# A change to a kernel

A Trainium2 kernel in Tile. Each change is traced through the code before it is run; then its result is given, and at the end why.

## The inputs

From the reference program:

~~~python
D_MODEL = 1024
BATCH = 1
SEQ = 2048
DEPTH = 1
CHUNK = 64
Q_BLOCK = 128
N_MEM = 256
EPS = 1e-6
FOX_HEADS = 8
FOX_HEAD_DIM = 64
FOX_WIDTH = FOX_HEADS * FOX_HEAD_DIM
GDN_HEADS = 4
GDN_HEAD_DIM = 128
GDN_WIDTH = GDN_HEADS * GDN_HEAD_DIM
CONV_K = 4
MEM_HEADS = 4
MEM_HEAD_DIM = 128
MEM_WIDTH = MEM_HEADS * MEM_HEAD_DIM
N_BRANCH = 3
BRANCH_WIDTH = 512
IN_SIZES = (FOX_WIDTH, FOX_WIDTH, FOX_WIDTH, FOX_HEADS, FOX_WIDTH,
            GDN_WIDTH, GDN_WIDTH, GDN_WIDTH, GDN_HEADS, GDN_HEADS, GDN_WIDTH,
            MEM_WIDTH, MEM_WIDTH,
            N_BRANCH * D_MODEL)
N_IN = sum(IN_SIZES)
kernel_name = 'hybrid_fox_gdn_memory_gated_merge'
_drawn_inputs = setup_inputs
def setup_inputs(seed: int = 0) -> dict:
    key = jax.random.key(seed)
    ks = jax.random.split(key, 16)
    f32 = jnp.float32
    x = jax.random.normal(ks[0], (BATCH, SEQ, D_MODEL), f32)
    mem = jax.random.normal(ks[1], (BATCH, N_MEM, D_MODEL), f32)
    norm_g = 1.0 + 0.02 * jax.random.normal(ks[2], (DEPTH, D_MODEL), f32)
    w_in = jax.random.normal(ks[3], (DEPTH, D_MODEL, N_IN), f32) * (D_MODEL ** -0.5)
    b_fg = 1.0 + 3.0 * jax.random.uniform(ks[4], (DEPTH, FOX_HEADS), f32)
    b_merge = 0.02 * jax.random.normal(ks[5], (DEPTH, N_BRANCH * D_MODEL), f32)
    conv_w = jax.random.normal(ks[6], (DEPTH, CONV_K, 3 * GDN_WIDTH), f32) * (CONV_K ** -0.5)
    a_log = jnp.log(jax.random.uniform(ks[7], (DEPTH, GDN_HEADS), f32, 1.0, 16.0))
    dt0 = jnp.exp(jax.random.uniform(ks[8], (DEPTH, GDN_HEADS), f32,
                                     float(np.log(1e-3)), float(np.log(1e-1))))
    dt_bias = dt0 + jnp.log(-jnp.expm1(-dt0))
    gdn_norm_g = 1.0 + 0.02 * jax.random.normal(ks[9], (DEPTH, GDN_HEAD_DIM), f32)
    mem_norm_g = 1.0 + 0.02 * jax.random.normal(ks[10], (DEPTH, D_MODEL), f32)
    w_mem_kv = jax.random.normal(ks[11], (DEPTH, D_MODEL, 2 * MEM_WIDTH), f32) * (D_MODEL ** -0.5)
    w_branch = jax.random.normal(ks[12], (DEPTH, N_BRANCH, BRANCH_WIDTH, D_MODEL), f32) * (BRANCH_WIDTH ** -0.5)
    w_out = jax.random.normal(ks[13], (DEPTH, D_MODEL, D_MODEL), f32) * (0.5 * D_MODEL ** -0.5)
    final_norm_g = 1.0 + 0.02 * jax.random.normal(ks[14], (D_MODEL,), f32)
    return {'x': x, 'mem': mem, 'norm_g': norm_g, 'w_in': w_in, 'b_fg': b_fg,
            'b_merge': b_merge, 'conv_w': conv_w, 'a_log': a_log, 'dt_bias': dt_bias,
            'gdn_norm_g': gdn_norm_g, 'mem_norm_g': mem_norm_g, 'w_mem_kv': w_mem_kv,
            'w_branch': w_branch, 'w_out': w_out, 'final_norm_g': final_norm_g}
def setup_inputs(seed=0):
    import zlib
    import numpy as np
    out = dict(_drawn_inputs(seed))
    spreads = {}
    factors = {'mem': 3.612,
     'norm_g': 8.0,
     'b_merge': 21.69,
     'gdn_norm_g': 64.0,
     'mem_norm_g': 8.0,
     'w_mem_kv': 3.419,
     'final_norm_g': 8.257}
    for name, (base, spread) in spreads.items():
        noise = np.random.default_rng([zlib.crc32(name.encode()), seed]).standard_normal(out[name].shape)
        drawn = base * np.exp(spread * noise) if base else spread * noise
        out[name] = __import__('jax').numpy.asarray(drawn.astype(out[name].dtype))
    for name, factor in factors.items():
        out[name] = (out[name] * factor).astype(out[name].dtype)
    return out
~~~

## The kernel

This version passes the check below. Parts that the changes do not touch are left out, as marked.

~~~python
import collections
import heapq
import itertools
from contextlib import ExitStack
import concourse.bass as bass
import concourse.tile as tile
from concourse import mybir
from concourse.masks import make_identity
from concourse._compat import with_exitstack
F32 = mybir.dt.float32
F32R = mybir.dt.float32r
BF16 = mybir.dt.bfloat16
AF = mybir.ActivationFunctionType
ALU = mybir.AluOpType
AX = mybir.AxisListType
PSUM = bass.MemoryType.PSUM
DRAM = bass.MemoryType.DRAM
P = 128
EPS = 1e-6
INF = float("inf")
class Plan:
    LAT = 0.35
    RATE = 320.0
    def __init__(self):
        self.t = {"act": 0.0, "dve": 0.0, "pool": 0.0}
        self.pe = 0.0
        self.sp = 0.0
        self.bus = 0.0
        self.parts = []
        self.events = []
        self.n = 0
    def at(self, t, fn):
        self.n += 1
        heapq.heappush(self.events, (t, self.n, fn))
    def op(self, eng, dur, after=0.0):
        start = max(self.t[eng], after)
        self.t[eng] = start + dur
        return start + dur + self.LAT
    def act(self, n, after=0.0):
        return self.op("act", 0.17 + 0.00085 * n, after)
    def dve(self, n, after=0.0):
        return self.op("dve", 0.15 + 0.00105 * n, after)
    def pool(self, n, after=0.0):
        return self.op("pool", 0.19 + 0.0022 * n, after)
    def dma(self, kb=0.0, after=0.0):
        start = max(self.pe, self.sp, after)
        self.sp = start + 0.45
        self.bus = max(self.bus, start) + kb / self.RATE
        return max(start + 3.0, self.bus + 2.5)
    def add(self, gen, first=False):
        part = [gen, None]
        try:
            part[1] = next(gen)
        except StopIteration:
            return
        self.parts.insert(0 if first else len(self.parts), part)
    def run(self, last):
        last = [last, next(last)]
        def when(part):
            w = part[1][0]
            return w() if callable(w) else w
        while self.parts or last or self.events:
            while self.events and self.events[0][0] <= self.pe:
                heapq.heappop(self.events)[2]()
            order = self.parts + ([last] if last else [])
            for part in order:
                if when(part) <= self.pe:
                    break
            else:
                self.pe = min([when(part) for part in order] + [e[0] for e in self.events[:1]], default=self.pe)
                if self.pe == INF:
                    raise RuntimeError("the parts wait for each other")
                continue
            self.pe += part[1][1]
            try:
                part[1] = part[0].send(self.pe + self.LAT)
            except StopIteration:
                if part is last:
                    last = None
                else:
                    self.parts.remove(part)
class Feed:
    def __init__(self, pl, n):
        self.pl, self.left, self.asked = pl, n, collections.deque()
    def ask(self, load, use):
        self.asked.append((load, use))
        self.pump()
    def pump(self):
        while self.asked and self.left:
            load, use = self.asked.popleft()
            self.left -= 1
            tile, t = load()
            self.pl.at(t, lambda: self.landed(use, tile))
    def landed(self, use, tile):
        use(tile)
        self.left += 1
        self.pump()
class Stores:
    def __init__(self, pl):
        self.pl, self.q = pl, collections.deque()
    def ask(self, t, fn, tile=True):
        self.q.append((fn, tile))
        self.pl.at(t, lambda: self.go(fn))
    def go(self, fn):
        while any(f is fn for f, _ in self.q):
            self.q.popleft()[0]()
    def leave(self, n):
        while sum(tile for _, tile in self.q) > n:
            self.q.popleft()[0]()
class Ring:
    def __init__(self, pool, tag, n):
        self.pool, self.tag, self.free, self.i = pool, tag, [0.0] * n, 0
    def when(self):
        return self.free[self.i % len(self.free)]
    def take(self, name):
        k = self.i % len(self.free)
        self.i += 1
        self.free[k] = INF
        t = self.pool.tile([P, 512], F32, tag=self.tag, name=name, bufs=len(self.free))
        return t, k
    def done(self, k, t):
        self.free[k] = t
class Banks:
    class User:
        def __init__(self, banks, limit):
            self.banks, self.limit, self.mine = banks, limit, {}
        def when(self):
            t = sorted(self.mine.values())
            return max(min(self.banks.free), t[-self.limit] if len(t) >= self.limit else 0.0)
        def take(self, name):
            b = self.banks
            k = b.free.index(min(b.free))
            for u in b.users:
                u.mine.pop(k, None)
            b.free[k] = self.mine[k] = INF
            return b.pool.tile([P, 512], F32, tag=f"{b.tag}{k}", name=name, bufs=1), k
        def done(self, k, t):
            self.banks.free[k] = self.mine[k] = t
    def __init__(self, pool, tag, n):
        self.pool, self.tag, self.free, self.users = pool, tag, [0.0] * n, []
    def user(self, limit):
        self.users.append(Banks.User(self, limit))
        return self.users[-1]
def later(*ws):
    return lambda: max(w() if callable(w) else w for w in ws)
def four(ps):
    return ps.rearrange("p (a b) -> p a b", a=4)
@with_exitstack
def tile_trunk(ctx, tc, x, mem, norm_g, w_in, w_v, w_lg, b_fg, b_mg, conv_w, a_log, dt_b,
               gdn_g, mem_g, w_kv, w_br, w_out, final_g, out):
    nc = tc.nc
    S, D = x.shape
    NM = mem.shape[0]
    KT = D // P
    NG = S // 512
    NCH = S // P
    CPS = min(8, NCH)
    NSET = NCH // CPS
    pl = Plan()
    const = ctx.enter_context(tc.tile_pool(name="const", bufs=1))
    dram = ctx.enter_context(tc.tile_pool(name="dram", bufs=1, space=DRAM))
    psd = ctx.enter_context(tc.tile_pool(name="psd", bufs=2, space=PSUM))
    rd = Ring(psd, "d", 2)
    def bc(ap, n):
        return ap.unsqueeze(2).to_broadcast([ap.shape[0], ap.shape[1], n])
    ident = const.tile([P, P], F32, name="ident")
    make_identity(nc, ident)
    m32 = const.tile([P, P], F32, name="m32")
# ... lines 169 to 171 left out
    gn_col = const.tile([P, 1], F32, name="gn_col")
    bmg = const.tile([P, 24], F32, name="bmg")
    cw = const.tile([P, 12, 4], F32, name="cw")
    def move(dst, src, kb=0.0, after=0.0):
        nc.sync.dma_start(dst, src)
        return pl.dma(kb, after)
    def load_consts():
        move(gn_col, gdn_g)
        move(bmg, b_mg)
        nc.vector.tensor_scalar(bmg, bmg, 0.5, None, ALU.mult)
        move(cw, conv_w)
    Gt = const.tile([P, NCH, 4], F32, name="Gt")
    Bt = const.tile([P, NCH, 4], F32, name="Bt")
    WQ = const.tile([P, NCH, 4], F32, name="WQ")
    EGL = const.tile([P, NCH, 4], F32, name="EGL")
    dqh = [dram.tile([P, 4, 512], F32, name=f"dqh{g}") for g in range(NG)]
    dql = [dram.tile([P, 4, 512], F32, name=f"dql{g}") for g in range(NG)]
    dkh = [dram.tile([P, 4, 512], F32, name=f"dkh{g}") for g in range(NG)]
    dkl = [dram.tile([P, 4, 512], F32, name=f"dkl{g}") for g in range(NG)]
    dv = [dram.tile([P, 8, 4, P], F32, name=f"dv{g}") for g in range(NG)]
    dza = [dram.tile([P, 4, 512], F32, name=f"dza{g}") for g in range(NG)]
    dzb = [dram.tile([P, 4, 512], F32, name=f"dzb{g}") for g in range(NG)]
    dzm = [dram.tile([P, 4, 512], F32, name=f"dzm{g}") for g in range(NG)]
    dgq = [dram.tile([P, 4, 12, P], F32, name=f"dgq{g}") for g in range(NG)]
    dgt = [dram.tile([P, 24, 512], F32, name=f"dgt{g}") for g in range(NG)]
    dya = [dram.tile([P, 4, 512], F32, name=f"dya{g}") for g in range(NG)]
    dyb = [dram.tile([P, 4, 2, 512], F32, name=f"dyb{g}") for g in range(NG)]
    dym = [dram.tile([P, 4, 2, 512], F32, name=f"dym{g}") for g in range(NG)]
    dpt = [[dram.tile([P, 8, 512], F32, name=f"dpt{n}_{g}") for g in range(NG)] for n in range(2)]
    dF = dram.tile([2, 8, S], F32, name="dF")
    dG = [dram.tile([4, 512], F32, name=f"dG{g}") for g in range(NG)]
    dkq = [dram.tile([P, 8, P], F32, name=f"dkq{c}") for c in range(NCH)]
    dau = [dram.tile([P, 4, 2, P], F32, name=f"dau{c}") for c in range(NCH)]
    dkv = [dram.tile([P, 8, P], F32, name=f"dkv{c}") for c in range(NCH)]
    dblk = [dram.tile([CPS * 16, 1024], F32, name=f"dblk{s}") for s in range(NSET)]
    dinv = [dram.tile([CPS * 16, 2, 1024], F32, name=f"dinv{s}") for s in range(NSET)]
    dL = [dram.tile([2, 512], F32, name=f"dL{n}") for n in range(8 * NG)]
    dR = [dram.tile([512], F32, name=f"dR{n}") for n in range(8 * NG)]
    AHEAD = 0.4
    def rsqrt(pool, dst, src, n, tag, after):
        yield after - AHEAD, 0.0
        s = pool.tile([P, n], F32, tag=tag + "s", name=tag + "s")
        nc.scalar.activation(s, src, AF.Sqrt)
        after = pl.op("act", 1.6, after)
        yield after - AHEAD, 0.0
        r = pool.tile([P, n], F32, tag=tag + "r", name=tag + "r")
        nc.vector.reciprocal(r, s)
        t = pool.tile([P, n], F32, tag=tag + "t", name=tag + "t")
        nc.vector.tensor_mul(t, r, r)
        nc.vector.tensor_mul(t, t, src)
        nc.vector.tensor_scalar(t, t, -0.5, 1.5, ALU.mult, ALU.add)
        nc.vector.tensor_mul(dst, r, t)
        return pl.op("dve", 0.9, after)
    HA = list(range((NG + 1) // 2))
    HB = list(range((NG + 1) // 2, NG))
    sA, sB, sW = ExitStack(), ExitStack(), ExitStack()
    wp = sW.enter_context(tc.tile_pool(name="wp", bufs=2, side="right"))
    hpB = sB.enter_context(tc.tile_pool(name="hpB", bufs=1, side="right"))
    hpA = sA.enter_context(tc.tile_pool(name="hpA", bufs=1, side="right"))
    hh = [(hpA if g in HA else hpB).tile([P, KT, 512], F32R, name=f"hh{g}") for g in range(NG)]
    hl = [(hpA if g in HA else hpB).tile([P, KT, 512], F32R, name=f"hl{g}") for g in range(NG)]
    ps1 = ExitStack()
    psw = ps1.enter_context(tc.tile_pool(name="psw", bufs=3, space=PSUM))
# ... lines 235 to 239 left out
    def load_x(pool, src, row, bufs):
        xt = pool.tile([P, D], F32, tag="xt", name="xt", bufs=bufs)
        return xt, move(xt, src[row: row + P, :], 512)
    def rms_transposed(pool, load, ntile, g_bc, hi, lo, col0, ring, batch, on_dve=(), parts=1):
        tend = 0.0
        for t0 in range(0, ntile, batch):
            ss = pool.tile([P, batch], F32, tag="ss", name="ss")
            xts = []
            t1 = 0.0
            for t in range(t0, t0 + batch):
                xt, td = load(t)
                acc = ss[:, t - t0:t - t0 + 1]
                if t in on_dve:
                    jk = pool.tile([P, D], F32, tag="jkv", name="jkv", bufs=1)
                    nc.vector.scalar_tensor_tensor(jk, xt, 1.0, xt, ALU.mult, ALU.mult, accum_out=acc)
                    t1 = pl.dve(D, td)
                else:
                    n = D // parts
                    sp = acc if parts == 1 else pool.tile([P, parts], F32, tag="sp", name="sp")
                    for q in range(parts):
                        jk = pool.tile([P, n], F32, tag="jk", name="jk", bufs=1)
# ... lines 261 to 263 left out
                    t1 = pl.act(D, td)
                xts.append(xt)
            nc.vector.tensor_scalar(ss, ss, 1.0 / D, EPS, ALU.mult, ALU.add)
            rs = pool.tile([P, batch], F32, tag="rs", name="rs")
# ... lines 268 to 286 left out
    def load_w(src, nm, eng_lo=None):
        kt = src.shape[1]
        cell = []
        def load():
            raw = wp.tile([P, kt, P], F32, tag="wraw", name=f"wr_{nm}")
            return raw, move(raw, src, kt * 64)
        def use(raw):
            hi = wp.tile([P, kt, P], F32R, tag="whi", name=f"wh_{nm}")
            nc.scalar.copy(hi, raw)
            lo = wp.tile([P, kt, P], F32R, tag="wlo", name=f"wl_{nm}")
            t = pl.act(kt * P, pl.pe)
            if eng_lo is None:
                nc.gpsimd.tensor_sub(lo, raw, hi.bitcast(F32))
                t = pl.pool(kt * P, t)
            else:
                eng_lo.tensor_sub(lo, raw, hi.bitcast(F32))
                t = pl.dve(kt * P, t)
            cell.extend((hi, lo, t))
        w_feed.ask(load, use)
        return cell
    def there(*cells):
        return lambda: max(c[2] if c else INF for c in cells)
    def mm3k(ps, wh, wl, xh, xl, k):
        kt = wh.shape[1]
        nc.tensor.matmul(ps, wh[:, k, :], xh[:, k, :], start=(k == 0), stop=False)
        nc.tensor.matmul(ps, wh[:, k, :], xl[:, k, :], start=False, stop=False)
        nc.tensor.matmul(ps, wl[:, k, :], xh[:, k, :], start=False, stop=(k == kt - 1))
    outs = Stores(pl)
    def ev_tile(nm):
        outs.leave(2)
        return wp.tile([P, 512], F32, tag="ev", name=nm, bufs=3)
    def ev_v(g, a, ps):
        full = hpA.tile([P, 544], F32, tag="xb", name="vf", bufs=2)
# ... lines 320 to 330 left out
    def ev_split(dh, dl, i):
        def f(g, ps):
            th = ev_tile("evh").bitcast(F32R)
            nc.scalar.copy(th, ps)
            e = pl.act(512, pl.pe)
            outs.ask(e, lambda: move(dh[g][:, i, :], th.bitcast(F32), 256))
            tl = ev_tile("evl").bitcast(F32R)
            nc.vector.tensor_sub(tl, ps, th.bitcast(F32))
            e = pl.dve(512, e)
            outs.ask(e, lambda: move(dl[g][:, i, :], tl.bitcast(F32), 256))
            return e
        return f
    def ev_silu2(dst, i):
        def f(g, ps):
            t = ev_tile("evt")
            nc.scalar.activation(t, ps, AF.Tanh, scale=0.5)
            nc.vector.scalar_tensor_tensor(t, t, 1.0, ps, ALU.add, ALU.mult)
            e = pl.dve(512, pl.act(512, pl.pe))
            outs.ask(e, lambda: move(dst[g][:, i, :], t, 256))
            return e
        return f
    def ev_gate(i):
        def f(g, ps):
            t = ev_tile("evg")
            nc.scalar.activation(t, ps, AF.Tanh, bias=bmg[:, i:i + 1], scale=0.5)
            e = pl.act(512, pl.pe)
            outs.ask(e, lambda: move(dgt[g][:, i, :], t, 256))
            return e
        return f
    def ev_conv(i, wi):
        prev = [None]
        def f(g, ps):
            xb = hpA.tile([P, 544], F32, tag="xb", name="xb", bufs=2)
# ... lines 364 to 378 left out
        return f
    def ev_silu(dst, i):
        def f(g, ps):
            t = ev_tile("evs")
            nc.scalar.activation(t, ps, AF.Silu)
            e = pl.act(512, pl.pe)
            outs.ask(e, lambda: move(dst[g][:, i, :], t, 256))
            return e
        return f
    def part_norm():
        with tc.tile_pool(name="p0", bufs=2) as p0:
            warm = p0.tile([P, 1], F32, name="warm", bufs=1)
            nc.vector.memset(warm, 1.0)
            nc.scalar.activation(warm, warm, AF.Sqrt)
            g_bc = p0.tile([P, D], F32, name="g_bc", bufs=1)
# ... lines 394 to 407 left out
    def part_logits():
        with tc.tile_pool(name="lg", bufs=1) as lg:
            wraw = lg.tile([P, KT, 16], F32, name="lgraw")
            move(wraw, w_lg, 64)
            wlh = lg.tile([P, KT, P], F32R, name="wlh")
# ... lines 413 to 417 left out
            bias = lg.tile([64, 1], F32, name="lgb")
            coef = lg.tile([64, 1], F32, name="lgc")
            sgn = lg.tile([64, 1], F32, name="lgs")
# ... lines 421 to 429 left out
            rmask = lg.tile([64, 512], F32, name="rmask")
            nc.vector.memset(rmask, 1.0)
            nc.vector.memset(rmask[:, ::P], 0.0)
            loc = lg.tile([64, S], F32, name="loc")
            t0 = pl.op("dve", 3.0, pl.dma()) + 3.0
            for g in range(NG):
# ... lines 436 to 444 left out
                z = lg.tile([64, 512], F32, tag="z", name="z", bufs=2)
# ... lines 446 to 448 left out
                sg = lg.tile([64, 512], F32, tag="sg", name="sg", bufs=2)
                nc.scalar.activation(sg, z, AF.Sigmoid)
                nc.vector.tensor_scalar(z, z, bias, sgn, ALU.add, ALU.mult)
                e = lg.tile([64, 512], F32, tag="e", name="e")
                nc.vector.scalar_tensor_tensor(e, z, -1.0, z, ALU.mult, ALU.min)
                nc.scalar.activation(e, e, AF.Exp)
                p1 = lg.tile([64, 512], F32, tag="p1", name="p1")
                nc.vector.tensor_scalar(p1, e, 1.0, None, ALU.add)
                l1 = lg.tile([64, 512], F32, tag="l1", name="l1")
# ... lines 458 to 477 left out
            tot = lg.tile([8, NCH + 1], F32, name="tot")
            nc.vector.memset(tot, 0.0)
            nc.vector.tensor_copy(tot[:, 1:NCH + 1], loc[0:8, P - 1::P])
            car = lg.tile([8, NCH + 1], F32, name="car")
            one = lg.tile([8, NCH + 1], F32, name="one")
            nc.vector.memset(one, 1.0)
            nc.vector.tensor_tensor_scan(car, one, tot, 0.0, ALU.mult, ALU.add)
            for g in range(NG):
                F = loc[0:8, g * 512:(g + 1) * 512]
# ... lines 487 to 489 left out
                Fh = lg.tile([8, 512], F32R, tag="Fh", name="Fh")
                nc.vector.tensor_copy(Fh, F)
                Fl = lg.tile([8, 512], F32R, tag="Fl", name="Fl")
# ... lines 493 to 497 left out
    NT = NM // P
    msc = float(P) ** -0.5
    mem_s = {"left": 4 * NG, "kv": 0, "q": 0, "pr": 0, "y": 0, "PT": 0, "nready": INF, "ready": INF}
    def split(hi, lo, src, n, after):
        nc.scalar.copy(hi, src)
        nc.vector.tensor_sub(lo, src, hi.bitcast(F32))
        return pl.dve(n, pl.act(n, after))
    def part_memory():
        mks = ExitStack()
        mkv = mks.enter_context(tc.tile_pool(name="mkv", bufs=1))
        for nm in ("mkh", "mkl"):
            mem_s[nm] = mkv.tile([P, 4, NM], F32R, name=nm)
        for nm in ("mvh", "mvl"):
            mem_s[nm] = mkv.tile([P, NT, 4, P], F32R, name=nm)
        with tc.tile_pool(name="mn", bufs=1) as mn:
            mnh = mn.tile([P, KT, NM], F32R, name="mnh")
            mnl = mn.tile([P, KT, NM], F32R, name="mnl")
            g_bc = mn.tile([P, D], F32, name="mg_bc")
# ... lines 516 to 521 left out
        with tc.tile_pool(name="mm", bufs=2) as mp:
# ... lines 523 to 525 left out
    def ev_kv(j):
        def f(g, ps):
            if j < 4:
                e = split(mem_s["mkh"][:, j, :], mem_s["mkl"][:, j, :], ps[:, 0:NM], NM, pl.pe)
                mem_s["kv"] += 1
                return e
            vt = mem_s["mn"].tile([P, NM], F32, tag="vt", name="vt")
            nc.scalar.copy(vt, ps[:, 0:NM])
            e = pl.act(NM, pl.pe)
            pl.add(part_vt(j, vt, e))
            return e
        return f
    def part_vt(j, vt, t2):
        yield later(t2, rc.when), 0.22
        pt, kb = rc.take("ptkv")
        for t in range(NT):
            nc.tensor.transpose(pt[:, t * P:(t + 1) * P], vt[:, t * P:(t + 1) * P], ident)
        rc.done(kb, split(mem_s["mvh"][:, :, j - 4, :], mem_s["mvl"][:, :, j - 4, :],
                          pt[:, 0:NM].rearrange("p (t n) -> p t n", t=NT), NM, pl.pe))
        mem_s["kv"] += 1
    def ev_mem(h):
        def f(g, ps):
            mp = mem_s["mp"]
            qh = mp.tile([P, 512], F32R, tag="mqh", name="mqh")
            ql = mp.tile([P, 512], F32R, tag="mql", name="mql")
            e = split(qh, ql, ps, 512, pl.pe)
            pl.add(part_mem_attn(mem_s["q"], g, h, qh, ql, e))
            mem_s["q"] += 1
            return e
        return f
    def part_mem_attn(n, g, h, qh, ql, tq):
        mp, mkh, mkl, mvh, mvl = (mem_s[n] for n in ("mp", "mkh", "mkl", "mvh", "mvl"))
        yield (lambda: 0.0 if mem_s["pr"] == n and mem_s["y"] >= n - 1 else INF), 0.0
        zm = mp.tile([P, 512], F32, tag="zm", name="zm")
        move(zm, dzm[g][:, h, :], 256)
        prs = []
        for t2 in range(2):
# ... lines 563 to 570 left out
            st = mp.tile([P, 4, 2], F32, tag="mst", name="mst")
# ... lines 572 to 574 left out
            pr = mp.tile([P, 2, NM], F32, tag="pr", name="pr")
# ... lines 576 to 584 left out
        for t2 in range(2):
            pr, t1 = prs[t2]
            yield later(t1, rc.when, lambda: 0.0 if mem_s["PT"] == n else INF), 0.44
            if t2 == 0:
                PTh = mp.tile([P, NT, 512], F32R, tag="PTh", name="PTh", bufs=1)
                PTl = mp.tile([P, NT, 512], F32R, tag="PTl", name="PTl", bufs=1)
# ... lines 591 to 600 left out
        po, kb = rc.take("pom")
# ... lines 602 to 610 left out
        yh = mp.tile([P, 512], F32, tag="yh", name="yh", bufs=1)
# ... lines 612 to 620 left out
    def part_gdn_a():
        with tc.tile_pool(name="ga", bufs=2) as ga:
            nxt = {}
            def load_chunk(c):
                g, cc = divmod(c, 4)
                kqv = ga.tile([P, 12, P], F32, tag="kqv", name="kqv")
                move(kqv, dgq[g][:, cc], 768)
                Gb = ga.tile([P, 4, P], F32, tag="Gb", name="Gb")
                nxt[c] = kqv, Gb, move(Gb, dG[g][:, cc * P:(cc + 1) * P].partition_broadcast(P), 256) + 1.0
            for c in range(NCH):
# ... lines 631 to 637 left out
                gam = ga.tile([P, 4, P], F32, tag="gam", name="gam")
# ... lines 639 to 641 left out
                sm = ga.tile([P, 8, 4], F32, tag="sm", name="sm")
                ssk, ssq, cs, rin, kds, nt, tp = (sm[:, i, :] for i in range(7))
                jk = ga.tile([P, P], F32, tag="gjk", name="gjk")
                KV = ga.tile([P, 8, P], F32, tag="KV", name="KV")
# ... lines 646 to 692 left out
                AU = ga.tile([P, 4, 2, P], F32, tag="AU", name="AU")
# ... lines 694 to 707 left out
                eG = ga.tile([P, 4, P], F32, tag="eG", name="eG")
# ... lines 709 to 721 left out
    def load_wv(pool):
        v_s["w"] = hi, lo = [pool.tile([P, KT, 512], F32R, name=n) for n in ("wvh", "wvl")]
        def piece(i):
            k = slice(2 * i, 2 * i + 2)
            def load():
                raw = wp.tile([P, 2, 512], F32, tag="wraw", name="wr_v")
                return raw, move(raw, w_v[:, k, :], 512)
            def use(raw):
                nc.scalar.copy(hi[:, k], raw)
                nc.gpsimd.tensor_sub(lo[:, k], raw, hi[:, k].bitcast(F32))
                t = pl.pool(1024, pl.act(1024, pl.pe))
                v_s["left"] -= 1
                if not v_s["left"]:
                    v_s["ready"] = t
            w_feed.ask(load, use)
        for i in range(KT // 2):
            piece(i)
    def values_if(ready, must):
        if v_s["done"] or not must and not ready():
            return
        for g in range(NG):
# ... lines 743 to 756 left out
    def part_gdn_inv():
        with tc.tile_pool(name="gi", bufs=1) as gi:
            load_wv(gi)
            NB = CPS * 16
            for s in range(NSET):
                E = gi.tile([NB, 32, 32], F32, tag="bk", name="bk")
# ... lines 763 to 766 left out
                tmp = gi.tile([NB, 32, 32], F32, tag="tmp", name="tmp")
                for i in range(1, 32):
                    yield t1 - AHEAD, 0.0
                    nc.vector.tensor_tensor(tmp[:, 0:i, 0:i], E[:, 0:i, 0:i],
                                            E[:, 0:i, i].unsqueeze(1).to_broadcast([NB, i, i]), ALU.mult)
                    nc.vector.tensor_reduce(E[:, 0:i, i], tmp[:, 0:i, 0:i], AX.X, ALU.add, negate=True)
                    t1 = pl.op("dve", 0.5 + 0.0033 * i * i, t1 - pl.LAT)
                yield t1 - AHEAD, 0.0
                nc.vector.tensor_copy(tmp, E.rearrange("p j i -> p i j"))
                t1 = pl.dve(1024, t1)
                yield t1 + 2.0, 0.0
                move(dinv[s][:, 0], E.rearrange("p j i -> p (j i)"), 512)
                t1 = move(dinv[s][:, 1], tmp.rearrange("p j i -> p (j i)"), 512)
            yield t1 + 1.0, 0.0
            yield (lambda: 0.0 if v_s["done"] else INF), 0.0
    def part_gdn_b():
        gbs = ExitStack()
        gb = gbs.enter_context(tc.tile_pool(name="gb", bufs=1))
        dd = gb.tile([P, 2, 4, P], F32, name="dd")
        nc.gpsimd.memset(dd, 0.0)
        St0 = gb.tile([P, 4, P], F32, tag="St", name="St0", bufs=2)
        nc.gpsimd.memset(St0, 0.0)
        inv = {}
        st = {"S": St0, "lev": 0, "chain": 0, "out": 0}
        def tmp(nm, tag, n):
            return gb.tile([P, 4, P], F32, tag=tag, name=nm, bufs=n)
        def levels():
            for c in range(NCH):
                s, c8 = divmod(c, CPS)
                yield (lambda: 0.0 if st["chain"] >= c - 1 else INF), 0.0
                U = tmp("U", "U", 2)
                move(U, dau[c][:, :, 0, :], 256)
# ... lines 799 to 804 left out
                yield t1, 0.0
                U32 = tmp("U32", "lv", 2)
                nc.gpsimd.tensor_tensor(U32, U, m32.unsqueeze(1).to_broadcast([P, 4, P]), ALU.mult)
                t1 = pl.pool(512, t1)
# ... lines 809 to 811 left out
                for h in range(4):
                    nc.tensor.matmul(pB[:, h], U32[:, h], dd[:, 1, h], start=True, stop=True)
                Bs = tmp("Bs", "lv", 2)
                nc.scalar.copy(Bs, pB)
                t1 = pl.act(512, pl.pe + pl.LAT)
# ... lines 817 to 822 left out
                E = tmp("E", "E", 2)
# ... lines 824 to 831 left out
                ET = gb.tile([64, 4, 64], F32, tag="ET", name="ET")
# ... lines 833 to 840 left out
                B2 = gb.tile([P, 4, 64], F32, tag="B2", name="B2")
# ... lines 842 to 853 left out
        def chain():
            yield pl.pe + 2.0, 0.0
            for c in range(NCH):
                g, cc = divmod(c, 4)
                yield (lambda: 0.0 if st["out"] >= c - 1 else INF), 0.0
                KQ = gb.tile([P, 8, P], F32, tag="KQ", name="KQ")
                move(KQ, dkq[c], 512)
                KV = gb.tile([P, 8, P], F32, tag="KV2", name="KV2")
                move(KV, dkv[c], 512)
                Aq = tmp("Aq", "Aq", 1)
                td = move(Aq, dau[c][:, :, 1, :], 256)
                zb = tmp("zb", "zb", 1)
                move(zb, dzb[g][:, :, cc * P:(cc + 1) * P], 256)
                St = st["S"]
                yield later(td, lambda: inv[c][1] - 1.5 if c in inv else INF, rc.when), 0.88
                E, te = inv[c]
# ... lines 870 to 873 left out
                X = tmp("X", "ch", 3)
                nc.vector.tensor_tensor(X, KV[:, 4:8], pZ, ALU.subtract)
                t1 = pl.dve(512, pl.pe + pl.LAT)
                rc.done(kb, t1)
                Se = tmp("Se", "ch", 3)
                nc.gpsimd.tensor_tensor(Se, St, bc(EGL[:, c, :], P), ALU.mult)
                ts = pl.pool(512, pl.pe)
# ... lines 881 to 885 left out
                Y = tmp("Y", "ch", 3)
# ... lines 887 to 892 left out
                for h in range(4):
                    nc.tensor.matmul(pS[:, h], KV[:, h], Y[:, h], start=True, stop=True)
                Sn = tmp("Sn", "St", 2)
                nc.vector.tensor_tensor(Sn, Se, pS, ALU.add)
                t2 = pl.dve(512, max(pl.pe + pl.LAT, ts))
                rc.done(kb, t2)
                yield later(t1, rg.when), 1.75
                pO, kb = rg.take("pO")
                pO = four(pO)
                for h in range(4):
                    nc.tensor.matmul(pO[:, h], KQ[:, 4 + h], St[:, h], start=True, stop=False)
                    nc.tensor.matmul(pO[:, h], Aq[:, h], Y[:, h], start=False, stop=True)
                st["S"] = Sn
                st["chain"] = c + 1
                pl.add(tail(c, pO, kb, zb))
        def tail(c, pO, kb, zb):
            g, cc = divmod(c, 4)
            so = gb.tile([P, 4], F32, tag="so", name="so")
            jk = gb.tile([P, P], F32, tag="jk2", name="jk2")
            for h in range(4):
                nc.scalar.activation(jk, pO[:, h], AF.Square, accum_out=so[:, h:h + 1])
            t1 = pl.op("act", 1.9, pl.pe + pl.LAT)
            yield t1 - AHEAD, 0.0
            nc.vector.scalar_tensor_tensor(so, so, 1.0 / P, WQ[:, c, :], ALU.mult, ALU.add)
            t1 = pl.op("dve", 0.3, t1)
            ro = gb.tile([P, 4], F32, tag="ro", name="ro")
            t1 = yield from rsqrt(gb, ro, so, 4, "gb", t1)
            ob = tmp("ob", "ob", 1)
            nc.vector.tensor_tensor(ob, pO, bc(ro, P), ALU.mult)
            t1 = pl.dve(512, t1)
            rg.done(kb, t1)
            yield later(t1, rc.when), 0.44
            pR, kb = rc.take("pR")
            pR = four(pR)
            for h in range(4):
                nc.tensor.transpose(pR[:, h], ob[:, h], ident)
            nc.vector.scalar_tensor_tensor(zb, pR, gn_col, zb, ALU.mult, ALU.mult)
            e = pl.dve(512, pl.pe + pl.LAT)
            rc.done(kb, e)
            yield e - AHEAD, 0.0
            hi, lo = ob.bitcast(F32R), zb.bitcast(F32R)
            nc.scalar.copy(hi, zb)
            e = pl.act(512, e)
            nc.gpsimd.tensor_sub(lo, zb, ob)
            e = pl.pool(512, e)
            yield e, 0.0
            for i, v in enumerate((ob, zb)):
                move(dyb[g][:, :, i, cc * P:(cc + 1) * P], v, 256, e)
            st["out"] = c + 1
        pl.add(chain())
        pl.add(levels())
        yield (lambda: 0.0 if st["out"] == NCH else INF), 0.0
        gbs.close()
    def part_fox():
# ... lines 947 to 949 left out
        psx = fs.enter_context(tc.tile_pool(name="psx", bufs=2, space=PSUM))
        ro, rq, banks = Ring(psx, "o", 1), Ring(psx, "q", 1), Banks(psx, "s", 4)
        rs, rp = banks.user(3), banks.user(3)
        LAG = 3
        fx = fs.enter_context(tc.tile_pool(name="fx", bufs=1))
        NK, NQ = 6, 4
        KA = [fx.tile([P, 512], F32R, name=f"KA{i}") for i in range(NK)]
        KB = [fx.tile([P, 512], F32R, name=f"KB{i}") for i in range(NK)]
        QA = [fx.tile([P, 512], F32R, name=f"QA{i}") for i in range(NQ)]
        QB = [fx.tile([P, 512], F32R, name=f"QB{i}") for i in range(NQ)]
        blk = fx.tile([P, 4, P], F32, name="blk")
        Vs = [fx.tile([P, 4, 192], F32R, name=f"Vs{i}") for i in range(NK)]
        ones = fx.tile([P, P], F32R, name="ones")
        mneg = fx.tile([P, 512], F32, name="mneg")
# ... lines 964 to 966 left out
        mnegT = fx.tile([P, P], F32, name="mnegT")
# ... lines 968 to 981 left out
        mts = [fx.tile([P, 100], F32R, name=f"mt{i}") for i in range(2)]
        for i in range(2):
            nc.vector.memset(mts[i].bitcast(F32), 0.0)
        kready, vready, qready, mready = {}, {}, {}, {}
        st = {"s": 0, "pv": 0, "L": 0, "gate": 0}
        NU = 8 * NG
        def kv(h, g):
            return (NG * h + g) % NK
        def free(h, g):
            i = NG * h + g - NK
            return 0 if i < 0 else NG * (i // NG + 1)
        def prep():
            for h in range(8):
                hp, hj = divmod(h, 2)
                r = slice(64 * hj, 64 * hj + 64)
                for g in range(NG):
                    yield (lambda: 0.0 if st["s"] >= free(h, g) else INF), 0.0
                    a, b = KA[kv(h, g)].bitcast(F32), KB[kv(h, g)].bitcast(F32)
                    move(a[64:66], dF[:, h, g * 512:(g + 1) * 512], 4)
                    move(a[0:64], dkh[g][r, hp, :], 128)
                    move(b[0:64], dkh[g][r, hp, :], 128)
                    kready[h, g] = move(b[64:128], dkl[g][r, hp, :], 128)
                    yield (lambda: 0.0 if st["pv"] >= free(h, g) else INF), 0.0
                    V = Vs[kv(h, g)]
                    vready[h, g] = move(V[:, :, 0:128].bitcast(F32), dv[g][:, h], 256)
                    yield vready[h, g], 0.0
        def load_q(n):
            h, G = divmod(n, NG)
            hp, hj = divmod(h, 2)
            r = slice(64 * hj, 64 * hj + 64)
            a, b = QA[n % NQ].bitcast(F32), QB[n % NQ].bitcast(F32)
            move(a[66:68], dF[:, h, G * 512:(G + 1) * 512], 4)
            move(a[0:64], dqh[G][r, hp, :], 128)
            move(b[64:128], dqh[G][r, hp, :], 128)
            qready[n] = move(b[0:64], dql[G][r, hp, :], 128)
        def maxima():
            load_q(0)
            load_q(1)
            for n in range(NU):
                h, G = divmod(n, NG)
                QAn, mt = QA[n % NQ], mts[n % 2]
                nmx = fx.tile([P, 4, NG], F32, tag="nmx", name="nmx", bufs=2)
# ... lines 1024 to 1047 left out
                if n + 2 < NU:
                    yield (lambda: 0.0 if st["s"] >= n + 3 - NQ else INF), 0.0
                    load_q(n + 2)
        z_feed = Feed(pl, 2)
        def sums(n, oS, acc, ta):
            h, G = divmod(n, NG)
            hp, hj = divmod(h, 2)
            r = slice(64 * hj, 64 * hj + 64)
            yield (lambda: ta if st["L"] == n else INF), 0.0
            ah = fx.tile([P, 512], F32R, tag="ah", name="ah", bufs=1)
            al = fx.tile([P, 512], F32R, tag="al", name="al", bufs=1)
# ... lines 1059 to 1068 left out
            def store(t):
                move(dya[G][r, hp, :], oS[0:64], 128, t)
                state["pv"] = max(state["pv"], n + 1)
                stored.add(n)
            if n >= NU - LAST:
                den = fx.tile([64, 512], F32, tag="zl", name="den", bufs=2)
# ... lines 1075 to 1091 left out
            lr = fx.tile([P, 2, 4], F32, tag="lr", name="lr", bufs=4)
            t1 = move(lr, dL[n].rearrange("s (p j) -> p s j", j=4), 4)
            yield t1 + 1.5, 0.0
            rl = fx.tile([P, 4], F32, tag="rl", name="rl", bufs=4)
# ... lines 1096 to 1101 left out
            def load():
                zl = fx.tile([64, 512], F32, tag="zl", name="zl", bufs=2)
                return zl, move(zl, dR[n].partition_broadcast(64), 128)
            def use(zl):
                nc.gpsimd.tensor_mul(oS[0:64], oS[0:64], zl)
                t = pl.pool(512, pl.pe)
                pl.at(t + 0.5, lambda: store(t))
            z_feed.ask(load, use)
        stored = set()
        def low_parts(item, ps, kb, ph, w, t):
            def f():
                plo = fx.tile([P, 512], F32R, tag="pl", name="plo", bufs=LAG + 1)
                nc.vector.tensor_sub(plo[:, 0:w], ps[:, 0:w], ph[:, 0:w].bitcast(F32))
                e = pl.dve(w, t)
                rp.done(kb, e)
                item.extend((plo, e))
            pl.at(t - 0.4, f)
        def values():
            for n in range(NU):
# ... lines 1121 to 1123 left out
                NT = 4 * G + 4
                yield (lambda: mready.get(n, INF) if st["L"] >= n - 2 and st["gate"] >= n - 1 else INF), 0.0
                acc = fx.tile([P, 512], F32, tag="acc", name="acc", bufs=3)
                za = fx.tile([64, 512], F32, tag="za", name="za", bufs=2)
# ... lines 1128 to 1131 left out
                def add(t, c0, w, ph, t1):
                    def f():
                        if t:
                            nc.gpsimd.tensor_add(acc[:, c0:512], acc[:, c0:512], ph[:, 0:w].bitcast(F32))
                        else:
                            nc.gpsimd.tensor_copy(acc, ph.bitcast(F32))
                        fill["ta"] = pl.pool(w, t1)
                    pl.at(t1 - 0.4, f)
                for t in range(NT + LAG):
                    if t < NT:
# ... lines 1142 to 1152 left out
                        ph = fx.tile([P, 512], F32R, tag="ph", name="ph", bufs=LAG + 1)
# ... lines 1154 to 1162 left out
                    if t >= LAG:
# ... lines 1164 to 1171 left out
                        V = Vs[kv(h, t0 // 4)][:, t0 % 4]
# ... lines 1173 to 1175 left out
                oS = fx.tile([P, 512], F32, tag="oT", name="oT", bufs=OB)
# ... lines 1177 to 1189 left out
                def gate(oT=oT, za=za, e=e):
                    nc.gpsimd.tensor_mul(oT, oT, za)
                    pl.pool(512, e)
                    st["gate"] += 1
                pl.at(e - 0.4, gate)
                pl.add(sums(n, oS, acc, fill["ta"]), True)
        OB, LAST = 4, 2
# ... lines 1197 to 1202 left out
    def part_side():
        yield from part_norm()
        yield from part_logits()
        yield from part_memory()
        yield from part_gdn_a()
        yield from part_gdn_inv()
        yield from part_gdn_b()
        yield from part_fox()
    class Job:
        def __init__(self, src, nm, groups, xs, evac, ready=None, eng_lo=None, mark=None, n=512, pre=None):
            self.src, self.nm, self.groups, self.xs, self.evac, self.n, self.pre = src, nm, groups, xs, evac, n, pre
            self.ready, self.eng_lo, self.mark = ready or (lambda g: 0.0), eng_lo, mark
# ... lines 1215 to 1235 left out
    def hx(g):
        return hh[g], hl[g]
    def in_job(j, evac, groups=None, **kw):
        groups = range(NG) if groups is None else groups
        return Job(w_in[j if j < 8 else j - 4], f"in{j}_{list(groups)[0]}", groups, hx, evac, **kw)
    def dense():
# ... lines 1242 to 1284 left out
        def first_half():
            outs.leave(0)
            sA.close()
            state["gates_a"] = True
            yield 0.0, 0.0
# ... lines 1290 to 1295 left out
        bp = bs.enter_context(tc.tile_pool(name="bp", bufs=1, side="right"))
        bx = bxs.enter_context(tc.tile_pool(name="bx", bufs=1, side="right"))
        src_y = [dya, dyb, dym]
        W = {}
        wb_feed, y_feed = Feed(pl, 2), Feed(pl, 2)
        def load_wb(n, d):
            cell = W[n, d] = []
            def load():
                raw = bp.tile([P, 4, P], F32, tag="wbr", name="wbr", bufs=2)
                return raw, move(raw, w_br[n, d], 256)
            def use(raw):
                hi = bp.tile([P, 4, P], F32R, tag=f"wbh{d}", name=f"wbh{d}")
                nc.scalar.copy(hi, raw)
                lo = bp.tile([P, 4, P], F32R, tag=f"wbl{d}", name=f"wbl{d}")
                nc.gpsimd.tensor_sub(lo, raw, hi.bitcast(F32))
                cell.extend((hi, lo, pl.pool(512, pl.act(512, pl.pe))))
            wb_feed.ask(load, use)
        def load_y1(n, g, k):
            cell = []
            if n:
                hi = bp.tile([P, 512], F32R, tag="yh", name="yh", bufs=YB)
                lo = bp.tile([P, 512], F32R, tag="yl", name="yl", bufs=YB)
# ... lines 1318 to 1320 left out
            def load():
                raw = bp.tile([P, 512], F32, tag="yr", name="yr", bufs=2)
                return raw, move(raw, src_y[n][g][:, k, :], 256)
            def use(raw):
                hi = bp.tile([P, 512], F32R, tag="yh", name="yh", bufs=YB)
                lo = bp.tile([P, 512], F32R, tag="yl", name="yl", bufs=YB)
                cell.extend((hi, lo, split(hi, lo, raw, 512, pl.pe)))
            y_feed.ask(load, use)
            return cell
        def load_y(n, g, ks):
            return [load_y1(n, g, k) for k in ks]
        YB, GB, GX = 8, 5, 5
# ... lines 1333 to 1355 left out
        def load_gate(n, g, d, ahead=0):
            if (n, g, d) not in gates:
                parts.leave(GB + GX - 3)
                pool, bufs = next(turn)
                gt = pool.tile([P, 512], F32, tag="gt", name="gt", bufs=bufs)
                move(gt, dgt[g][:, n * 8 + d, :], 256)
                gates[n, g, d] = [gt, None]
            ld = gates[n, g, d]
            if n != 1 and ahead < 2 and ld[1] is None:
                ld[1] = bp.tile([P, 512], F32, tag="pp", name="pp", bufs=3)
                move(ld[1], dpt[n // 2][g][:, d, :], 256)
            return None if ahead else gates.pop((n, g, d))
        def gated(ps, ld):
            gt, pp = ld
            nc.vector.scalar_tensor_tensor(gt, gt, 1.0, ps, ALU.add, ALU.mult)
            e = pl.dve(512, pl.pe + pl.LAT)
            w = e
            if pp is not None:
                nc.gpsimd.tensor_add(gt, gt, pp)
                w = pl.pool(512, e)
            return gt, e, w
        def ev_dram(n, g, d, ps, ld):
            gt, e, w = gated(ps, ld)
            parts.ask(w + 1.0, lambda: move(dpt[2 // (n + 1)][g][:, d, :], gt, 256, w))
            return e
# ... lines 1381 to 1385 left out
        def fox_at(n):
            return lambda: 0.0 if state["pv"] >= n else INF
        ya = {}
        adone = [False] * (NG + 1)
        def load_ya():
            for g in range(NG):
                yield (lambda: 0.0 if (adone[g - 2] if g > 1 else not g or adone[-1]) else INF), 0.0
                for k in range(4):
                    yield fox_at((2 * k + 1) * NG + g + 1), 0.0
                    ya[g, k] = load_y(0, g, [k])[0]
        seq = [(n, g) for n in (1, 2) for g in range(NG)]
        for i, (n, g) in enumerate(seq):
            def mid():
                if i + 1 < len(seq):
                    nxt.append(load_y(*seq[i + 1], range(4)))
                else:
                    pl.add(load_ya())
            yield from branch(n, g, nxt.pop(0), rd, ev_dram, mid, seq[i + 1] if i + 1 < len(seq) else None)
        def load_pair(u, d):
            g, v = divmod(u, 2)
            cs = slice(256 * v, 256 * v + 256)
            gt = bp.tile([P, 2, 256], F32, tag="gt", name="gt", bufs=GB)
            move(gt, dgt[g][:, d:d + 2, cs], 256)
            pp = bp.tile([P, 2, 256], F32, tag="pp", name="pp", bufs=3)
            move(pp, dpt[0][g][:, d:d + 2, cs], 256)
            pairs.append((gt, pp))
        parts.leave(0)
        pairs, todo = collections.deque(), collections.deque((u, d) for u in range(2 * NG) for d in range(0, 8, 2))
# ... lines 1414 to 1417 left out
        psf = ctx.enter_context(tc.tile_pool(name="psf", bufs=2, space=PSUM))
        ra, ro = Ring(psf, "a", 3), Ring(psf, "b", 3)
        f3 = ctx.enter_context(tc.tile_pool(name="f3", bufs=1))
        woh = f3.tile([P, KT, D], F32R, name="woh")
        wol = f3.tile([P, KT, D], F32R, name="wol")
        fg = f3.tile([P, D], F32, name="fg")
        wo = {}
        wo_feed = Feed(pl, 2)
        def load_wo(k):
            def load():
                raw = f3.tile([P, D], F32, tag="ld3", name="wor", bufs=2)
                return raw, move(raw, w_out[k], 512)
            def use(raw):
                nc.scalar.copy(woh[:, k], raw)
                t = pl.act(D, pl.pe)
                lo = nc.gpsimd if k % 2 else nc.vector
                lo.tensor_sub(wol[:, k], raw, woh[:, k].bitcast(F32))
                wo[k] = pl.pool(D, t) if k % 2 else pl.dve(D, t)
            wo_feed.ask(load, use)
        wo_left = collections.deque(range(KT))
        merged = {}
        def halves(u, d, n, v, after):
            mh, ml = merged[u][0:2]
            nc.scalar.activation(mh[:, d:d + n], v, AF.Copy, scale=0.5)
            nc.vector.scalar_tensor_tensor(ml[:, d:d + n], v, 0.5, mh[:, d:d + n].bitcast(F32), ALU.mult, ALU.subtract)
            merged[u][2] = pl.dve(256 * n, pl.act(256 * n, after))
        def new_merged(u):
            merged[u] = [f3.tile([P, KT, 256], F32R, tag=t, name=t, bufs=2) for t in ("mh", "ml")] + [0.0]
        def branch_half(u):
# ... lines 1447 to 1451 left out
            for d in range(0, 8, 2):
# ... lines 1453 to 1455 left out
                for _ in range(min(2, len(wo_left))):
                    load_wo(wo_left.popleft())
                    if not wo_left:
                        move(fg, final_g.partition_broadcast(P), 512)
                gt, pp = pairs.popleft()
# ... lines 1461 to 1474 left out
        tiles = {"on": 0, "done": 0}
        def finish(row, xt, s2, e):
            yield e - AHEAD, 0.0
            ss = f3.tile([P, 1], F32, tag="ss3", name="ss3", bufs=2)
            nc.vector.tensor_tensor(ss, s2[:, 0:1], s2[:, 1:2], ALU.add)
            nc.vector.tensor_scalar(ss, ss, 1.0 / D, EPS, ALU.mult, ALU.add)
            rs = f3.tile([P, 1], F32, tag="rs3", name="rs3", bufs=2)
# ... lines 1482 to 1489 left out
        def out_half(u):
            mh, ml, tm = merged.pop(u)
            for t in range(2):
                row = u * 256 + t * P
                n = tiles["on"]
                yield (lambda: 0.0 if tiles["done"] >= n - 1 else INF), 0.0
                tiles["on"] += 1
                xt = f3.tile([P, D], F32, tag="x3", name="x3", bufs=2)
# ... lines 1498 to 1500 left out
                s2 = f3.tile([P, 2], F32, tag="s23", name="s23", bufs=2)
                for hf in range(2):
# ... lines 1503 to 1513 left out
                    if jk is None:
                        jk = f3.tile([P, D], F32, tag="ld3", name="jk3", bufs=2)
# ... lines 1516 to 1526 left out
def _layout(i):
    import numpy as np
    c = np.ascontiguousarray
    w = np.asarray(i["w_in"])[0]
    wd = np.concatenate([w[:, 0:1024], w[:, 1544:3592], w[:, 3600:]], axis=1)
    wl = np.concatenate([w[:, 1536:1544], w[:, 3592:3600]], axis=1)
    def chunks(m):
        k, n = m.shape
        return c(m.reshape(k // P, P, n // P, P).transpose(2, 1, 0, 3))
    wb = np.asarray(i["w_branch"])[0]
    return {
        "x": c(np.asarray(i["x"])[0]),
        "mem": c(np.asarray(i["mem"])[0]),
        "norm_g": c(np.asarray(i["norm_g"])[0]),
        "w_in": chunks(wd),
        "w_v": c(w[:, 1024:1536].reshape(8, P, 512).transpose(1, 0, 2)),
        "w_lg": c(wl.reshape(8, P, 16).transpose(1, 0, 2)),
        "b_fg": c(np.asarray(i["b_fg"]).reshape(8, 1)),
        "b_mg": c(np.asarray(i["b_merge"]).reshape(24, P).T),
        "conv_w": c(np.asarray(i["conv_w"])[0].reshape(4, 12, P).transpose(2, 1, 0)),
        "a_log": c(np.asarray(i["a_log"]).reshape(4, 1)),
        "dt_b": c(np.asarray(i["dt_bias"]).reshape(4, 1)),
        "gdn_g": c(np.asarray(i["gdn_norm_g"]).reshape(P, 1)),
        "mem_g": c(np.asarray(i["mem_norm_g"])[0]),
        "w_kv": chunks(np.asarray(i["w_mem_kv"])[0]),
        "w_br": c(np.stack([chunks(wb[n]) for n in range(3)])),
        "w_out": c(np.asarray(i["w_out"])[0].reshape(8, P, 1024)),
        "final_g": c(np.asarray(i["final_norm_g"])),
    }
def kernel(**inputs):
# ... lines 1557 to 1560 left out
    for name, a in _layout(inputs).items():
        arrays[f"in_{name}"] = a
        args.append(nc.dram_tensor(f"in_{name}", a.shape, mybir.dt.from_np(a.dtype), kind="ExternalInput").ap())
    S, D = arrays["in_x"].shape
    args.append(nc.dram_tensor("out_0", (S, D), F32, kind="ExternalOutput").ap())
# ... lines 1566 to 1570 left out
~~~

## The check

Each version is built for the chip and then run in the instruction-level simulator with its race detector on. The run must end, and the outputs must be finite and agree with the reference within bounds. A version can fail by a data race, a semaphore race, a deadlock, NaN or inf, wrong values, a read of memory that it has not written, or a refusal by the build. The simulator fills memory that was never written with NaN and refuses most reads of bytes that still belong to an earlier tile. Tile gives a tile its slot at its first write; tiles of one tag take their slots in the order in which the code first writes them, while other ready work may be reordered; a deadlock over slots is found when the kernel is built. The race detector takes semaphore waits and drains, with what follows from them, as order. Queue order serves between TensorE's matmuls and transposes, except in the row-tile case below; on another engine it does not order a compute instruction's write after an earlier compute instruction's read, whatever the distance. It also counts as data races, when nothing orders them, two engines on one PSUM bank and 32-partition quadrant, reads included; two matmuls from different row tiles of one tiling mode into one bank and quadrant; and two Pool instructions in which different Q7 cores both read or both write the same 16 partitions, the cores being counted from each operand's start partition. A wait on an engine's compute instruction covers its earlier compute instructions. Most reads of SBUF or PSUM bytes last written under another tensor's name are refused, padding included.

## Change 1, to the kernel above

~~~diff
--- before.py
+++ after.py
@@ -172,8 +172,13 @@
     gn_col = const.tile([P, 1], F32, name="gn_col")
     bmg = const.tile([P, 24], F32, name="bmg")
     cw = const.tile([P, 12, 4], F32, name="cw")
+    queue = []
     def move(dst, src, kb=0.0, after=0.0):
-        nc.sync.dma_start(dst, src)
+        i = nc.sync.dma_start(dst, src).ins
+        if queue:
+            tc.add_manual_dep(i, queue.pop().name, mybir.DependencyInfo(
+                mybir.DependencyClass.NoSync, mybir.DependencyReason.DATA), reason="order")
+        queue.append(i)
         return pl.dma(kb, after)
     def load_consts():
         move(gn_col, gdn_g)
~~~

### Trace

1. The diff has one hunk. `queue = []` adds a Python list that holds at most one instruction. `move` now keeps the instruction of `nc.sync.dma_start(dst, src).ins`, and from the second call on it calls `tc.add_manual_dep(i, queue.pop().name, ...)` with class NoSync, then appends `i`. No buffer, bank, tag, shape or index changes. Every DMA issued through `move` on the SP queue is touched.

2. List handling. Call 1 finds the list empty and appends d0. Call 2 pops d0, links d1 with d0 and appends d1. In the middle, dk pops dk-1. The last call does the same. The list never holds two entries, so this is one unbroken chain over the whole kernel, including loads and stores of unrelated parts.

3. Direction of the edge. Is `i` the later end? The instruction object is given first and the other end only by name, which fits "`i` depends on the previous DMA". The opposite reading would put each earlier DMA behind the next one, against every store-then-reload pair such as `dgq` and `kqv`, and that would form a cycle. The kinder reading is taken from here on: DMAs issue in the order in which the code calls `move`.

4. Can NoSync lose a data wait? The edge adds order and no semaphore. The DMA notes of the Trainium skill say that DMAs on one queue are not ordered in completion; a dependent DMA needs the earlier one's semaphore. The tracked accesses of `dst` and `src` are still there, so those waits remain. Were the new edge to replace a tracked one between adjacent DMAs, a race would be possible; nothing printed shows that replacement.

5. Slots under a fixed order. A load into a tag with every slot taken must wait for the release of an older tile. Previously later DMAs could pass the blocked load. Now they cannot. The question is whether any load precedes, in code order, a store that its slot needs.

6. `w_feed`, type `Feed`: `load` allocates and moves, `landed` calls `use(tile)` before `left += 1` and `pump()`. The reads of the old `wraw` are emitted before the next load and are not DMAs. Both slots are safe.

7. `ev` has `bufs=3`. `ev_tile` runs `outs.leave(2)`, so at most two stores are pending before a third tile. Stores of older tiles are emitted before the fourth one is written. This closes.

8. `part_gdn_b`, `chain()`. `KQ`, `KV2`, `Aq` have one slot each; their readers in trip c are matmuls, a transfer or vector work of the same trip, as far as printed, and are emitted before trip c+1 loads. `zb` differs: `zb = tmp("zb", "zb", 1)` gives one slot, and `zb` is passed on by `pl.add(tail(c, pO, kb, zb))`.

9. Trip c=0: the gate needs `out >= -1`, true. `move(zb, dzb[g]...)` writes zb0, and the only slot is taken. At the end `st["chain"] = 1` and tail(0) is added. `Plan.add` runs it to its first `yield t1 - AHEAD`, where t1 is `pl.op("act", 1.9, ...)`, so it resumes at least about 1.85 us later.

10. Trip c=1: the gate is `st["out"] >= c - 1`, that is 0 >= 0, already true, and its duration is 0. `chain` was added before tail(0), so `run` meets it first in `self.parts`. Its moves of KQ1, KV1, Aq1 and zb1 are emitted now. Tail(0) still has to pass `rsqrt`, `pO`, the transposes, the copy and subtraction, and only then calls `move(dyb[g][:, :, i, ...], v, 256, e)` for `ob` and `zb`.

11. Could tail(0) finish first anyway? Parts ahead of `chain` would have to keep `pl.pe` busy through all of its waits. At c=2 the gate wants out >= 1, so tail(0) is done but tail(1) is not required; the same window exists in each of trips 1 to 15 (NCH = 16). One occurrence is enough.

12. Edges for c=1. The load of zb1 waits for the release of zb0, since the tag has one slot. That release depends on every accessor of zb0, the last being its `dyb` store. By the chain of step 3 that store comes after the load of zb1. Load zb1 → store zb0 → load zb1 is a cycle. Without the edge the ready store passed the blocked load, which is why the earlier version could build.

13. Other places: `lr` in `sums` and the kqv loads in `part_gdn_a` have lines left out (`values`, `sums`, `part_gdn_a` partly), so they are not judged. `.ins` and the dependency classes are ordinary builder names; their acceptance is not visible in the printed code.

14. Weighing. The slot cycle on `zb` rests on printed lines and does not vary with timing on the chip; the reversed edge direction would also end in a cycle. The lost-wait race of step 4 is only possible and would be met later. The forecast is a deadlock over slots, found when the kernel is built.

Verdict before the run: it deadlocks (chance of passing: 9 in 100).

### Result

The version deadlocked.

~~~text
DeadlockException: Deadlock detected!
Tile zb_9505 (needed by I-9506, InstDMACopy from kernel.py::177) is waiting for a slot of tag 'zb' (without tag= or offset=, a tile's tag is its name) of pool 'gb' (bufs=1); all of that tag's slots are held by zb_9301.
Tile ob_9754 (needed by I-9755, InstTensorTensor from kernel.py::926) is waiting for a slot of tag 'ob' (without tag= or offset=, a tile's tag is its name) of pool 'gb' (bufs=1); all of that tag's slots are held by ob_9558.
If the tiles on a line above must be live at the same time, raise bufs= for their tag or give some of them another tag.
  line 1571, in kernel: with tile.TileContext(nc) as tc:
~~~

## Trying a fix

Steps 10 and 12: zb_9505, the next trip's load, waits for zb_9301, whose `dyb` store the chain puts behind that load; ob_9754 waits for ob_9558, stored likewise. A repair must emit tail(c-1)'s stores before the load of zb; gating it inside `tail` needs no extra slot.

~~~diff
--- before.py
+++ after.py
@@ -868,6 +868,4 @@
                 Aq = tmp("Aq", "Aq", 1)
                 td = move(Aq, dau[c][:, :, 1, :], 256)
-                zb = tmp("zb", "zb", 1)
-                move(zb, dzb[g][:, :, cc * P:(cc + 1) * P], 256)
                 St = st["S"]
                 yield later(td, lambda: inv[c][1] - 1.5 if c in inv else INF, rc.when), 0.88
@@ -910,6 +908,6 @@
                 st["S"] = Sn
                 st["chain"] = c + 1
-                pl.add(tail(c, pO, kb, zb))
-        def tail(c, pO, kb, zb):
+                pl.add(tail(c, pO, kb))
+        def tail(c, pO, kb):
             g, cc = divmod(c, 4)
             so = gb.tile([P, 4], F32, tag="so", name="so")
@@ -923,9 +921,12 @@
             ro = gb.tile([P, 4], F32, tag="ro", name="ro")
             t1 = yield from rsqrt(gb, ro, so, 4, "gb", t1)
+            yield (lambda: 0.0 if st["out"] >= c else INF), 0.0
+            zb = tmp("zb", "zb", 1)
+            tz = move(zb, dzb[g][:, :, cc * P:(cc + 1) * P], 256)
             ob = tmp("ob", "ob", 1)
             nc.vector.tensor_tensor(ob, pO, bc(ro, P), ALU.mult)
             t1 = pl.dve(512, t1)
             rg.done(kb, t1)
-            yield later(t1, rc.when), 0.44
+            yield later(t1, tz, rc.when), 0.44
             pR, kb = rc.take("pR")
             pR = four(pR)
~~~

Tail(c) now loads zb and writes ob only once `out` is at least c, so both `dyb` stores of tail(c-1) stand earlier in the chain. Tail(c-1) needs nothing from tail(c), so the gate opens. The pool's size stays as it was. The open risk is a second such cycle later in the chain, in the gate loads or the fox part, whose lines are partly left out; the printed gates there look sufficient. Chance of passing: 72 in 100.

The patched version passed the check.

The run confirms the cycle and that no other deadlock or race shows with the chain left whole; the patched version was not run on a chip. The patch cures the fault: each tail issues its `zb` load after the previous tail's stores. It gives up loading `zb` ahead during `chain()` and puts each tail's `ob` write after the previous tail's stores in code order; the one slot of `ob` already held that write back until the previous tail's `ob` store was done. Adding `tz` to the later wait was not tested alone. The "must" of the try holds for one slot with the load and the stores in the chain: with two, `zb` of trip c would take the slot of trip c-2, whose stores the gate of trip c has already let through. That was not run.

## Why change 1 failed

With DMAs pinned to code order, a load into a full tag must come after the store that frees its slot. The single slot comes from the code and the message, and the fixed order from the added edges; that a slot is released only after all accessors of its tile is Tile's own rule. Before the change the ready store could be ordered ahead of the blocked load.

On a chip. The build stops while the instructions are being ordered, so no program exists and nothing reaches a chip.

The trace in hindsight. What step 8 says of `zb`, and steps 9, 10 and 12, decided it and hold: the single `zb` slot, the gate that admits trip c before the previous tail has stored, and the edge from the load to that store. Step 11 is wrong that busy parts ahead of `chain` could let tail(0) finish first: `run` takes the first ready part from the front of `self.parts`, `chain` stands there before tail(0), and its gate for trip 1 is open. Step 8 also counts a transfer among the readers of `KQ`, `KV2` and `Aq`, which no printed line shows. The message fits the direction taken in step 3, and the pass of the patched version, with the chain kept, bears it out. The runs also settle that the builder accepts `.ins` and the dependency call, left open in step 13. The trace did not foresee the `ob` line, though step 10 named the `ob` store. Which chunk jams is not shown. Step 6 took the type of `w_feed` from a left-out line; step 13 left `values`, `sums` and `part_gdn_a` unjudged, and the patched version passed with them as they were. The race doubted in step 4 did not show in that run.

To carry over. When a change pins DMAs to code order, check each tag that a DMA loads: every DMA that the release of the old tile depends on, directly or through other work, must be called before the load that takes its slot, above all where loads and stores sit in separately scheduled generators.
